# A change to a kernel

A Trainium2 kernel in raw Bass. Each change is traced through the code before it is run; then its result is given, and at the end why.

## The inputs

From the reference program:

~~~python
D_MODEL = 1024
BATCH = 1
SEQ = 256
DEPTH = 1
NSA_HEADS = 8
NSA_KV_GROUPS = 2
NSA_REP = NSA_HEADS // NSA_KV_GROUPS
NSA_DH = 64
CMP_LEN = 32
CMP_STRIDE = 16
CMP_HIDDEN = 256
SLC_BLOCK = 64
SLC_TOP_N = 16
WINDOW = 512
NSA_Q_CHUNK = 64
MLA_HEADS = 8
MLA_Q_RANK = 256
MLA_KV_RANK = 128
MLA_NOPE = 64
MLA_ROPE = 32
MLA_V = 64
MLA_Q_BLOCK = 128
ROPE_THETA = 10000.0
T5_BUCKETS = 32
T5_MAX_DIST = 128
PEER_HEADS = 8
PEER_N_KEYS = 128
PEER_N_EXPERTS = PEER_N_KEYS * PEER_N_KEYS
PEER_KEY_DIM = 128
PEER_TOPK = 16
PEER_TOKEN_CHUNK = 128
NORM_EPS = 1e-6
MASK_VALUE = -1e30
FORCE_BONUS = 1e4
NSA_Q_COLS = NSA_HEADS * NSA_DH
NSA_KV_COLS = 6 * NSA_KV_GROUPS * NSA_DH
NSA_GATE_COLS = 3 * NSA_HEADS
MERGE_GATE_COLS = 2 * D_MODEL
IN_SPLITS = (NSA_Q_COLS, NSA_KV_COLS, NSA_GATE_COLS, MLA_Q_RANK, MLA_KV_RANK, MLA_ROPE, MERGE_GATE_COLS)
IN_COLS = sum(IN_SPLITS)
kernel_name = "hybrid_nsa_mla_peer_layer"
~~~

The reference program's inputs, by name, type and shape:

~~~text
x: float32 [1, 256, 1024]
ln_mix_g: float32 [1, 1024]
w_in: float32 [1, 1024, 3768]
nsa_cmp_pos_k: float32 [1, 32, 64]
nsa_cmp_pos_v: float32 [1, 32, 64]
nsa_cmp_k_w1: float32 [1, 2048, 256]
nsa_cmp_k_w2: float32 [1, 256, 64]
nsa_cmp_v_w1: float32 [1, 2048, 256]
nsa_cmp_v_w2: float32 [1, 256, 64]
mla_q_norm_g: float32 [1, 256]
mla_kv_norm_g: float32 [1, 128]
mla_w_uq: float32 [1, 256, 768]
mla_w_ukv: float32 [1, 128, 1024]
w_branch_nsa: float32 [1, 512, 1024]
w_branch_mla: float32 [1, 512, 1024]
w_out: float32 [1, 1024, 1024]
ln_ffn_g: float32 [1, 1024]
peer_w_query: float32 [1, 1024, 1024]
peer_sub_keys: float32 [1, 8, 2, 128, 64]
peer_u: float32 [1, 16384, 1024]
peer_v: float32 [1, 16384, 1024]
t5_bias: float32 [32, 8]
ln_final_g: float32 [1024]
~~~

## The kernel

This version passes the check below. Parts that the changes do not touch are left out, as marked.

~~~python
import math
from contextlib import ExitStack
import numpy as np
import concourse.bass as bass
from concourse import mybir
P = 128
T = 256
NT = T // P
D = 1024
KT = D // P
H = 8
G = 2
R = H // G
DH = 64
CMP_LEN, CMP_STRIDE, CMP_HID = 32, 16, 256
NC = (T - CMP_LEN) // CMP_STRIDE + 1
NC0 = (P - CMP_LEN) // CMP_STRIDE + 1
LP = CMP_LEN // 2
Q_RANK, KV_RANK, NOPE, ROPE = 256, 128, 64, 32
QK = NOPE + ROPE
BUCKETS, MAX_DIST = 32, 128
NK = 128
TOPK = 16
EPS = 1e-6
MASKED = -1e30
Q_COLS = H * DH
REST = 3 * H + Q_RANK + KV_RANK + ROPE
K0 = Q_COLS
# ... lines 29 to 44 stand in the diff
KH = KT // 2
def build(nc, x, g_fin, w_in, w1k, w1v, w_uq, w_ukv,
          w_bn, w_bm, w_out, w_query, keys_t, u_t, v_t, t5, one_hot, keep_pack, early_pack, out):
    fp32, u32 = mybir.dt.float32, mybir.dt.uint32
# ... lines 49 to 51 left out
    with ctx:
        def sb(name, shape, dt=fp32):
            return ctx.enter_context(nc.sbuf_tensor(name, shape, dt))
        def sem(name):
            return ctx.enter_context(nc.semaphore(name))
        def strided(base, dims):
            return bass.AP(base.tensor, base.offset, [base.ap[0], *dims])
        def bcast(ap, n):
            return ap.unsqueeze(len(ap.shape)).to_broadcast([*ap.shape, n])
        def spread(ap, n):
            return ap.unsqueeze(1).to_broadcast([ap.shape[0], n, *ap.shape[1:]])
        big = sb("big", [P, NK * T])
        keep = sb("keep", [P, KEEP + 16])
        before = ctx.enter_context(ExitStack())
# ... lines 66 to 72 left out
        t5S = early("t5S", [BUCKETS + 1, H])
        work = early("work", [P, 5280])
        early_in = early("early_in", [P, EARLY])
        at = [0]
        def part(base, offset, *dims):
            n = int(np.prod(dims))
            v_ = base[:, offset:offset + n]
            if len(dims) == 2:
                return v_.rearrange("p (a b) -> p a b", b=dims[1])
            if len(dims) == 3:
                return v_.rearrange("p (a b c) -> p a b c", b=dims[1], c=dims[2])
            return v_
        ep = [0]
        def e_(*dims):
            ep[0] += int(np.prod(dims))
            return part(early_in, ep[0] - int(np.prod(dims)), *dims)
        def w_(*dims):
            at[0] += int(np.prod(dims))
            return part(work, at[0] - int(np.prod(dims)), *dims)
        def keep_(n):
            at[0] += n
            return part(keep, at[0] - n, n)
        win = part(big, 0, KT, PART_A)
        wb = part(big, 0, 2, 4, D)
        mgT = part(big, 8192, 2 * KT, T)
        qn = part(big, 12288, NT, H * QK)
        MG = 13824
        mslot = [part(big, MG + s * 2048, KT, 256) for s in range(2)]
        biasM = part(big, 17920, H, T)
        onat = [part(big, 19968 + s * 1024, NT, H * DH) for s in range(2)]
        wuq = part(big, 22016, 2, H * QK)
        wukv = part(big, 22016 + 1536, H * 2 * DH)
        mqT = part(big, 24576, H, T)
        xs = part(big, 24576, NT, D)
        mergedT = part(big, 24576, KT, T)
# ... lines 108 to 114 stand in the diff
        wo = part(area, 0, KT, D)
        wq = part(big, MG, KT, D)
        keysT = part(big, 12288, H, NK)
        qpT = part(big, 8192, H, T)
# ... lines 119 to 132 left out
        yT = part(big, 0, KT, T)
        ynat = part(big, 2048, NT, D)
        sq_fin = part(big, 4096, D)
        gfin = part(big, 8192, D)
        xnT3 = part(xnT, 0, KT, T)
        h3 = part(h, 0, NT, D)
        identS, iotaS, iota16S = keep_(P), keep_(NK), keep_(TOPK)
# ... lines 140 to 146 stand in the diff
        qT = w_(R, T)
        kT = w_(2, T)
        Vn = w_(NT, 2 * P)
        rest = w_(NT, REST)
        E = w_(2, 2, T)
        cT = part(work, at[0] - 2 * 2 * T, 3, T)
        hTk, hTv = w_(2, G * NC), w_(2, H * NC)
        kcT = w_(NC)
        vcs = w_(DH)
        Ec = w_(2, H * NC)
# ... lines 157 to 162 left out
        VB = part(sq, 0, H * DH)
        rot = [part(sq, n * P, H, ROPE // 2) for n in range(4)]
        ohS = part(sq, 0, DIST)[0:BUCKETS + 1, :]
# ... lines 166 to 170 left out
        raw = sb("raw", [P, RING * D])
        hi, lo = sb("hi", [P, 2 * D], f32r), sb("lo", [P, 2 * D], f32r)
# ... lines 173 to 180 left out
        iotaB = sb("iotaB", [P, NK], bf16)
        xh, xl = sb("xh", [P, KT * T], f32r), sb("xl", [P, KT * T], f32r)
        A = [part(A_, s * TB * NK, TB, NK) for s in range(2)]
        B = [[part(b, s * TB * HALF, TB, HALF) for b in B_] for s in range(2)]
# ... lines 185 to 191 stand in the diff
            sem(n) for n in ("w1_in", "w2_in", "wu_in", "wb_in", "wo_in", "wq_in", "keys_in"))
        raw_in = [sem(f"raw_in{n}") for n in range(RING)]
        xh_ready, xl_ready = sem("xh_ready"), sem("xl_ready")
        hi_ready, lo_ready, half_used = sem("hi_ready"), sem("lo_ready"), sem("half_used")
        wh_ready, wl_ready = sem("wh_ready"), sem("wl_ready")
        out_done, gfin_in = sem("out_done"), sem("gfin_in")
        dve_chain, act_chain = sem("dve_chain"), sem("act_chain")
        rev_ps, rev_sb = sem("rev_ps"), sem("rev_sb")
        ssq_ready, ms_ready, root_ready, xs_ready = (sem(n) for n in ("ssq_ready", "ms_ready", "root_ready", "xs_ready"))
        xT_ps, xnT_act, xnT_dve = sem("xT_ps"), sem("xnT_act"), sem("xnT_dve")
        job_done, job_act, job_dve = sem("job_done"), sem("job_act"), sem("job_dve")
        c_ssq, c_ms, c_root, cn_ready, kr_ready, rope_ready = (
            sem(n) for n in ("c_ssq", "c_ms", "c_root", "cn_ready", "kr_ready", "rope_ready"))
        hid_ps, hid_ready, kc_ps, kc_ready, vb_ready = (sem(n) for n in ("hid_ps", "hid_ready", "kc_ps", "kc_ready", "vb_ready"))
        L_done, L_free, max_ready, E_ready = (sem(n) for n in ("L_done", "L_free", "max_ready", "E_ready"))
        cmp_sub, cmp_exp, cmp_ready = sem("cmp_sub"), sem("cmp_exp"), sem("cmp_ready")
# ... lines 208 to 213 stand in the diff
        oT_ps, oT_ready = sem("oT_ps"), sem("oT_ready")
        br_done, br_free, merged_ready = sem("br_done"), sem("br_free"), sem("merged_ready")
        h_ps, h_ready = sem("h_ps"), sem("h_ready")
        qp_done, qp_ready, s_done, s_ready = (sem(n) for n in ("qp_done", "qp_ready", "s_done", "s_ready"))
        best_sub, best_exp, picks_ready, pT_done, pT_ready = (
            sem(n) for n in ("best_sub", "best_exp", "picks_ready", "pT_done", "pT_ready"))
        gelu_done, ab_ready, g_done, w_done = (sem(n) for n in ("gelu_done", "ab_ready", "g_done", "w_done"))
# ... lines 221 to 233 stand in the diff
            return m // 8, m // 4 % 2, m % 4
        def group(n):
            return n if n < 2 else 2 + (n - 2) // 2
        def act_jobs_before(n):
            return sum(j not in DVE_JOBS for j in range(n))
        def dve_jobs_before(n):
            return sum(j in DVE_JOBS for j in range(n))
        def wait_job_evacuated(eng, n):
            if n in DVE_JOBS:
# ... lines 243 to 260 stand in the diff
            sp.dma_start(wukv, w_ukv).then_inc(wu_in, 16)
            def merge_chunk(c):
                if c >= 2:
                    sp.wait_ge(job_done, J_MG + c - 2 + 1)
                lo = MERGE0 + c * 256
                sp.dma_start(mslot[c % 2], w_in_t[:, :, lo:lo + 256]).then_inc(merge_in[c % 2], 16)
            merge_chunk(0)
            merge_chunk(1)
            sp.wait_ge(job_done, J_V + 1)
            sp.dma_start(wb[:, 0], w_bn.rearrange("(k p) c -> p k c", p=P)).then_inc(wb_in, 16)
            sp.dma_start(wb[:, 1], w_bm.rearrange("(k p) c -> p k c", p=P)).then_inc(wb_in, 16)
            sp.wait_ge(hid_ps, 1)
            sp.dma_start(wo, w_out.rearrange("(k p) c -> p k c", p=P)).then_inc(wo_in, 16)
            for c in range(2, 8):
                merge_chunk(c)
            sp.wait_ge(job_done, JOBS)
            sp.dma_start(keysT, keys_t).then_inc(keys_in, 16)
            sp.wait_ge(oT_ps, 4)
            sp.dma_start(wq, w_query.rearrange("(k p) c -> p k c", p=P)).then_inc(wq_in, 16)
            sp.wait_ge(h_ps, 4)
            def load(src, slot, n):
                sp.dma_start(raw[:, slot * D:(slot + 1) * D], src[n]).then_inc(raw_in[slot], 16)
            for s in range(RING):
                load(u_t, s, s)
            with sp.Fori(1, NK // RING) as it:
                for s in range(RING):
                    sp.wait_ge(lo_ready, (it * RING + s - RING + 1) * 2)
                    load(u_t, s, it * RING + s)
            with sp.Fori(0, NK // RING) as it:
                for s in range(RING):
                    sp.wait_ge(lo_ready, (it * RING + s + NK - RING + 1) * 2)
                    load(v_t, s, it * RING + s)
            for i in range(NT):
                sp.wait_ge(out_ready, i + 1)
                sp.dma_start(out[i * P:(i + 1) * P, :], ynat[:, i]).then_inc(out_done, 16)
# ... lines 296 to 303 stand in the diff
            pool.dma_start(biasM, bass.AP(rev_dram, P - 1, [[DIST - 1, P], [P * DIST, H], [1, T]])).then_inc(bias_in, 16)
            with pool.Fori(0, 2 * NK // RING) as it:
                for s in range(RING):
                    for f in range(2):
                        pool.wait_ge(hi_ready, (it * RING + s) * 2 + f + 1)
                        a, b = s * D + f * KH * P, s % 2 * D + f * KH * P
                        nc.gpsimd.tensor_tensor(lo[:, b:b + KH * P], raw[:, a:a + KH * P],
                                                as_f32(hi[:, b:b + KH * P]), ALU.subtract).then_inc(lo_ready, 1)
            pool.wait_ge(half_used, 4 * NK)
# ... lines 313 to 327 stand in the diff
            nc.scalar.activation(rstd[:, 0:NT], ssq[:, 0:NT], ACT.Sqrt).then_inc(root_ready, 1)
            def gained_transposes(first, gain, done):
                act.wait_ge(const_in, CONSTS * 16)
                for q in (0, 2):
                    act.wait_ge(xT_ps, first + q + 1)
                    for m in range(4):
                        k = q % 2 * 4 + m
                        last = nc.scalar.activation(xnT3[:, k, (q // 2) * P:(q // 2 + 1) * P],
# ... lines 336 to 344 stand in the diff
                if n in (J_Q0, J_Q1):
                    last = nc.scalar.copy(qT[:, 2 * n:2 * n + 2], b[:, :].rearrange("p (a t) -> p a t", t=T))
                elif n == J_K:
                    last = nc.scalar.copy(kT, b[:, :].rearrange("p (a t) -> p a t", t=T))
                elif n in (J_R0, J_R1):
                    last = nc.scalar.copy(rest[:, n - J_R0], b[:, 0:REST])
                elif n == J_V:
                    last = nc.scalar.copy(Vn, b[:, :].rearrange("p (i c) -> p i c", i=NT))
                elif n == J_C:
                    for k in range(2):
                        last = nc.scalar.activation(cT[:, k], b[:, k * T:(k + 1) * T], ACT.Copy, scale=qgS[:, k:k + 1])
                elif n == J_CR:
                    nc.scalar.activation(cT[:, 2], b[:, 0:T], ACT.Copy, scale=kvgS[:, 0:1])
                    last = nc.scalar.copy(mkT[NOPE:QK], spread(b[NOPE:QK, T:2 * T], H))
                elif n < J_VM:
                    k = 2 * (n - J_KN)
                    last = nc.scalar.copy(mkT[0:NOPE, k:k + 2], b[0:NOPE, :].rearrange("p (a t) -> p a t", t=T))
                elif n < J_QN:
                    last = nc.scalar.copy(Vm[:, n - J_VM], b[:, :])
                elif n < J_QT:
                    i, half = divmod(n - J_QN, 2)
# ... lines 366 to 374 left out
                if n == J_R1:
                    act.wait_ge(job_act, act_jobs_before(J_R1) + 1)
# ... lines 377 to 381 left out
                    nc.scalar.copy(rstd[:, 2:6], ssq[:, 2:6]).then_inc(c_ssq, 1)
# ... lines 383 to 389 left out
            act.wait_ge(rev_out, 16)
            nc.scalar.activation(hidS, ps[6][0:G * NC, :], ACT.Gelu).then_inc(hid_act, 1)
            for n in range(J_KN, J_QT):
                evacuate(n)
            act.wait_ge(hT_ps, 1)
            for hid in range(2):
                nc.scalar.copy(hTk[:, hid], ps[7][:, hid * 32:hid * 32 + G * NC])
                src = ps[7][:, (2 + hid) * 32:(2 + hid) * 32 + G * NC].rearrange("p (g c) -> p g c", g=G)
                last = nc.scalar.copy(hTv[:, hid].rearrange("p (g r c) -> p g r c", g=G, r=R),
                                      src.unsqueeze(2).to_broadcast([P, G, R, NC]))
            last.then_inc(hid_ready, 1)
            act.wait_ge(kc_ps, 1)
            for g in range(G):
                nc.scalar.copy(kcT[g * DH:(g + 1) * DH, :], ps[6][g * DH:(g + 1) * DH, g * NC:(g + 1) * NC])
            nc.scalar.copy(vcs[0:H * NC, :], ps[6][0:H * NC, 64:64 + DH]).then_inc(kc_ready, 1)
# ... lines 405 to 411 stand in the diff
                    e = Ec[:, n].rearrange("p (h c) -> p h c", c=NC)[:, :, 0:ncv]
                    nc.scalar.activation(e, e, ACT.Exp).then_inc(cmp_exp, 1)
                else:
                    br, i, pr = unit(n)
                    act.wait_ge(max_ready, n - 1)
                    for j in range(2):
                        e = E[:, n % 2, j, 0:(i + 1) * P]
# ... lines 419 to 438 stand in the diff
                    act.wait_ge(job_act, act_jobs_before(JOBS))
                nc.scalar.activation(m, m, ACT.Sigmoid).then_inc(sig_ready, 1)
            act.wait_ge(h_ready, 4)
            for i in range(NT):
                link(nc.scalar.activation(S[:, i].rearrange("p a b -> p (a b)")[:, 0:D], h3[:, i], ACT.Square, accum_out=ssq[:, i:i + 1]))
            nc.scalar.copy(rstd[:, 0:NT], ssq[:, 0:NT]).then_inc(ssq_ready, 1)
            act.wait_ge(ms_ready, 2)
            nc.scalar.activation(rstd[:, 0:NT], ssq[:, 0:NT], ACT.Sqrt).then_inc(root_ready, 1)
            gained_transposes(4, gffn, 2)
            for j in range(4):
                act.wait_ge(qp_done, j + 1)
                nc.scalar.copy(qpT[:, 2 * j:2 * j + 2], ps[j][:, :].rearrange("p (a t) -> p a t", t=T)).then_inc(qp_ready, 1)
            for q in range(2 * 4):
                i, f = divmod(q, 4)
                act.wait_ge(s_done, q + 1)
                nc.scalar.copy(S[:, i, 4 * f:4 * f + 4],
                               ps[(q + 4) % 8][:, :].rearrange("p (a t) -> p a t", t=NK)).then_inc(s_ready, 1)
            nc.scalar.copy(xh[:, :], xnT[:, :]).then_inc(xh_ready, 1)
            def split(c, slot, it, early_=False):
                act.wait_ge(raw_in[slot], (it + 1) * 16)
                for f in range(2):
# ... lines 460 to 462 left out
                    nc.scalar.copy(hi[:, b:b + KH * P], raw[:, a:a + KH * P]).then_inc(hi_ready, 1)
# ... lines 464 to 469 left out
            def split_w(c, s):
                nc.scalar.copy(wh[:, s % 2 * T:(s % 2 + 1) * T], big[:, ds(c * T, T)]).then_inc(wh_ready, 1)
# ... lines 472 to 518 left out
            nc.scalar.copy(rstd[:, 0:4], ssq[:, 0:4]).then_inc(f_ssq, 1)
# ... lines 520 to 522 left out
        def _(dve):
            chain = [0]
            vec = nc.vector
            def link(ins):
                chain[0] += 1
                ins.then_inc(dve_chain, 1)
                dve.wait_ge(dve_chain, chain[0])
            def self_wait(ins, sem_, count):
                ins.then_inc(sem_, 1)
                dve.wait_ge(sem_, count)
            def norm_scale(turn):
                dve.wait_ge(ssq_ready, turn + 1)
                vec.tensor_scalar(ssq[:, 0:NT], rstd[:, 0:NT], 1.0 / D, EPS, ALU.mult, ALU.add).then_inc(ms_ready, 1)
                dve.wait_ge(root_ready, turn + 1)
                link(vec.reciprocal(ssq[:, 0:NT], rstd[:, 0:NT]))
                for i in range(NT):
                    vec.tensor_scalar(xs[:, i], h3[:, i], ssq[:, i:i + 1], None, ALU.mult).then_inc(xs_ready, 1)
            def gained_transposes(first, gain):
                for q in (1, 3):
                    dve.wait_ge(xT_ps, first + q + 1)
                    for m in range(4):
                        k = q % 2 * 4 + m
# ... lines 545 to 551 stand in the diff
            dve.wait_ge(const_in, CONSTS * 16)
            gained_transposes(0, gmix)
# ... lines 554 to 570 stand in the diff
                vec.tensor_scalar(rest[:, i, CQ0:CKV0], rest[:, i, CQ0:CKV0], ssq[:, 2 + i:3 + i], None, ALU.mult)
                last = vec.tensor_scalar(rest[:, i, CKV0:KR0], rest[:, i, CKV0:KR0], ssq[:, 4 + i:5 + i], None, ALU.mult)
            last.then_inc(cn_ready, 1)
            def rotate(x1, x2, c, s, heads, y1, y2):
# ... lines 575 to 580 left out
                return vec.tensor_tensor(y2, t[2], t[3], ALU.add)
            HR = ROPE // 2
            last = rotate(rest[:, :, KR0:KR0 + HR], rest[:, :, KR0 + HR:KR0 + ROPE], cosS, sinS, NT,
                          kpad[:, :, NOPE:NOPE + HR], kpad[:, :, NOPE + HR:QK])
            last.then_inc(kr_ready, 1)
            for i in range(NT):
                dve.wait_ge(job_act, act_jobs_before(J_QN + 2 * i + 1) + 1)
# ... lines 588 to 592 left out
            vec.tensor_tensor(VB[0:H * NC, :].rearrange("p (h d) -> p h d", d=DH), spread(vcs[0:H * NC, :], H),
                              bcast(hmaskS[0:H * NC, :], DH), ALU.mult).then_inc(vb_ready, 1)
            dve.wait_ge(bias_in, 16)
# ... lines 596 to 599 left out
            def combine(gr):
                dve.wait_ge(O_done, gr + 1)
# ... lines 602 to 606 left out
                else:
                    br, i, quad = (gr - 2) // 4, gr // 2 % 2 ^ 1, gr % 2
                    hs, dst = slice(4 * quad, 4 * quad + 4), onat[br // 2]
                    link(vec.reciprocal(sc[:, gr, hs], sums[:, br * 2 + i, hs]))
                    o = (strided(bank[:, quad * DH:quad * DH + 1], [[P, 4], [1, DH]]) if br < 2 else
                         strided(bank[:, 0:1], [[2 * P, 2], [P + DH, 2], [1, DH]]))
                w = sc[:, gr, hs]
                if br < 2:
                    gate = rest[:, i, 0:3 * H].rearrange("p (h b) -> p b h", b=3)
                    link(vec.tensor_tensor(w, w, gate[:, 0 if gr < 2 else br + 1, hs], ALU.mult))
                d = dst[:, i, hs.start * DH:hs.stop * DH]
                nh = hs.stop - hs.start
                if gr < 2 or br == 2:
                    shape = (lambda z: z.rearrange("p (a b d) -> p a b d", b=2, d=DH)) if br == 2 else (
                        lambda z: z.rearrange("p (h d) -> p h d", d=DH))
                    wb_ = bcast(w.rearrange("p (a b) -> p a b", b=2) if br == 2 else w, DH)
                    self_wait(vec.tensor_tensor(shape(d), o, wb_, ALU.mult), O_free, gr + 1)
                else:
# ... lines 625 to 631 stand in the diff
                k0 = CMP_LEN - 1 + (P if n == 0 else 0)
                dve.wait_ge(L_done, n + 1)
                self_wait(vec.scalar_tensor_tensor(
                    e, ps[2 + n][:, 0:H * 16].rearrange("p (h c) -> p h c", c=16)[:, :, 0:ncv], DH ** -0.5,
                    strided(biasM[:, 0, k0:k0 + 1], [[T, H], [CMP_STRIDE, ncv]]), ALU.mult, ALU.add), L_free, n + 1)
                link(vec.tensor_reduce(csum[:, n], e, AX.X, ALU.max))
                vec.tensor_tensor(e, e, bcast(csum[:, n], ncv), ALU.subtract).then_inc(cmp_sub, 1)
                dve.wait_ge(cmp_exp, n + 1)
                link(vec.tensor_tensor(e, e, spread(cmaskS[:, n, 0:ncv], H), ALU.mult))
                link(vec.tensor_reduce(csum[:, n], e, AX.X, ALU.add))
                self_wait(vec.tensor_scalar(csum[:, n], csum[:, n], 1e-30, None, ALU.max), cmp_ready, n + 1)
            for n in range(2, UNITS):
                br, i, pr = unit(n)
# ... lines 645 to 651 left out
                self_wait(vec.scalar_tensor_tensor(e, lg, scale, bias, ALU.mult, ALU.add), L_free, n + 1)
# ... lines 653 to 658 left out
            for c in range(KT):
# ... lines 660 to 665 left out
                self_wait(vec.tensor_tensor(mergedT[:, c], tmp[:, 0:T], tmp[:, T:2 * T], ALU.add), merged_ready, c + 1)
            for q in range(4):
# ... lines 668 to 670 left out
                last = vec.tensor_tensor(hh, hh, ps[q][:, :], ALU.add).then_inc(h_ready, 1)
# ... lines 672 to 676 left out
            for i in range(NT):
# ... lines 678 to 696 left out
                vec.tensor_tensor(best[i], best[i], bcast(gsum, TOPK), ALU.subtract).then_inc(best_sub, 1)
# ... lines 698 to 708 left out
            for i in range(NT):
# ... lines 710 to 712 left out
                self_wait(vec.tensor_tensor(picks[2][:, i].rearrange("p (h k) -> p h k", h=H), best[i], bcast(gsum, TOPK),
# ... lines 714 to 722 left out
            def spread_picks(it, s, half):
# ... lines 724 to 726 left out
                if not (half == 0 and isinstance(it, int) and it == 0 and s == 0):
                    dve.wait_ge(ab_ready, n + half * STEPS)
                vec.tensor_tensor(a, spread(iotaB[:, :], TB), bcast(i1T[:, tok], NK), ALU.is_equal)
                vec.tensor_tensor(b, spread(iotaB[:, half * HALF:(half + 1) * HALF], TB),
                                  bcast(i2T[:, tok], HALF), ALU.is_equal).then_inc(b_marked, 1)
                dve.wait_ge(b_marked, n + (half * STEPS + 1))
# ... lines 733 to 735 left out
            def weigh(it, s, half):
                n = it * UNROLL + s
                w = bigT[:, ds(n * TB, TB), half * HALF:(half + 1) * HALF]
                dve.wait_ge(g_done, n + (half * STEPS + 1))
# ... lines 740 to 780 left out
            link(vec.tensor_tensor(ssq[:, 4:6], strided(rstd[:, 0:1], [[2, NT]]), strided(rstd[:, 1:2], [[2, NT]]), ALU.add))
            vec.tensor_scalar(ssq[:, 4:6], ssq[:, 4:6], 1.0 / D, EPS, ALU.mult, ALU.add).then_inc(f_ms, 1)
# ... lines 783 to 785 left out
            for i in range(NT):
                for f in range(2):
                    c = slice(f * 512, (f + 1) * 512)
# ... lines 789 to 791 left out
        @block.tensor
        def _(pe):
            def mm(o, lhsT, rhs, start=True, stop=True, **kw):
# ... lines 795 to 802 stand in the diff
                    i = q // 2
                    pe.wait_ge(xs_ready, turn * NT + i + 1)
                    for m in range(4):
                        k = q % 2 * 4 + m
# ... lines 807 to 820 stand in the diff
                    pe.wait_ge(win_in[0], 16)
                    for j in range(2):
                        r = 2 * n + j
                        last = project(b[:, j * T:(j + 1) * T],
                                       lambda k: win[:, k, r * P:(r + 1) * P])
                elif n == J_K:
                    pe.wait_ge(win_in[1], 16)
# ... lines 828 to 839 stand in the diff
                            last = mm(b[:, i * T:(i + 1) * T], xnT3[:, k, i * P:(i + 1) * P], win[:, k, V0:REST0],
                                      start=k == 0, stop=k == KT - 1)
                elif n in (J_R0, J_R1):
                    pe.wait_ge(win_in[2], 16)
                    i = n - J_R0
                    for k in range(KT):
                        last = mm(b[:, 0:REST], xnT3[:, k, i * P:(i + 1) * P], win[:, k, REST0:CK0],
                                  start=k == 0, stop=k == KT - 1)
                elif n == J_C:
# ... lines 849 to 853 left out
                elif n == J_CR:
# ... lines 855 to 858 left out
                elif n < J_VM:
                    pe.wait_ge(wu_in, 32)
                    wait_job_evacuated(pe, J_CR)
                    for j in range(2):
                        hd = 2 * (n - J_KN) + j
                        last = mm(b[0:NOPE, j * T:(j + 1) * T], wukv[:, hd * 2 * DH:hd * 2 * DH + NOPE], cT[:, 2])
                elif n < J_QN:
                    i = n - J_VM
                    last = mm(b[:, :].rearrange("p (h d) -> p h d", d=DH), cT[:, 2, i * P:(i + 1) * P],
                              wukv.rearrange("p (h c) -> p h c", c=2 * DH)[:, :, NOPE:2 * DH])
                elif n < J_QT:
                    i, half = divmod(n - J_QN, 2)
                    for k in range(2):
                        last = mm(b[:, 0:384], cT[:, k, i * P:(i + 1) * P], wuq[:, k, half * 384:(half + 1) * 384],
                                  start=k == 0, stop=k == 1)
                elif n < J_MG:
                    pe.wait_ge(rope_ready, NT)
                    i, quad = divmod(n - J_QT, 2)
                    for j in range(4):
                        hd = quad * 4 + j
                        last = transpose(b[0:QK, j * P:(j + 1) * P], qn[:, i, hd * QK:(hd + 1) * QK])
# ... lines 880 to 892 stand in the diff
                              start=l == 0, stop=l == LP - 1)
            last.then_inc(hid_ps, 1)
            for n in range(J_KN, J_VM):
                job(n)
            pe.wait_ge(hid_act, 1)
            for m in range(4):
                last = transpose(ps[7][:, m * 32:m * 32 + G * NC], hidS[:, m * P:(m + 1) * P])
            last.then_inc(hT_ps, 1)
            for n in range(J_VM, J_QT):
                job(n)
            pe.wait_ge(hid_ready, 1)
            for hid in range(2):
                mm(ps[6][:, 0:G * NC], w2kS[:, hid], hTk[:, hid],
                   start=hid == 0, stop=hid == 1)
            for hid in range(2):
                last = mm(ps[6][0:H * NC, 64:64 + DH], hTv[:, hid], w2vS[:, hid], start=hid == 0, stop=hid == 1)
            last.then_inc(kc_ps, 1)
            pe.wait_ge(kc_ready, 1)
            def logits(n):
# ... lines 912 to 914 left out
                if n < 2:
                    for hd in range(H):
                        g, r = divmod(hd, R)
                        rows = slice(g * DH, (g + 1) * DH)
                        last = mm(b[:, hd * 16:hd * 16 + NC], qT[rows, r, n * P:(n + 1) * P], kcT[rows, :])
# ... lines 920 to 922 left out
                else:
                    br, i, pr = unit(n)
                    w = (i + 1) * P
                    for j in range(2):
                        hd = 2 * pr + j
                        o = b[:, j * T:j * T + w]
                        if br < 2:
                            g, r = divmod(hd, R)
                            rows = slice(g * DH, (g + 1) * DH)
                            last = mm(o, qT[rows, r, i * P:(i + 1) * P], kT[rows, br, 0:w])
# ... lines 933 to 938 stand in the diff
                if n < 2:
                    pe.wait_ge(cmp_ready, n + 1)
                    last = transpose(ps[4 + n][0:H * NC, 0:P], Ec[:, n])
                else:
                    br, i, pr = unit(n)
# ... lines 944 to 948 left out
                            last = transpose(ps[4 + n % 2][:, c:c + P], E[:, n % 2, j, k * P:(k + 1) * P])
                last.then_inc(T_done, 1)
                if n + 2 < UNITS:
# ... lines 952 to 959 stand in the diff
                    pe.wait_ge(O_free, gr - 1)
                pe.wait_ge(eT_ready, n + 1)
                b = ps[6 + gr % 2]
                if n < 2:
                    pe.wait_ge(vb_ready, 1)
                    last = mm(b[:, :], eT[n % 2][0:H * NC, 0:P], VB[0:H * NC, :])
                else:
                    for j in range(2):
                        hd = 2 * pr + j
                        for k in range(i + 1):
                            c = (j * (i + 1) + k) * P
                            val = Vn[:, k, br * P:(br + 1) * P] if br < 2 else Vm[:, k, hd // 2 * P:(hd // 2 + 1) * P]
                            last = mm(b[:, hd % 4 * P:(hd % 4 + 1) * P], eT[n % 2][:, c:c + P], val, start=k == 0, stop=k == i)
                last.then_inc(V_done, 1)
# ... lines 974 to 985 stand in the diff
                if c >= 2:
                    pe.wait_ge(br_free, c - 1)
                for m in range(2):
                    last = project(ps[c % 2 + 4][:, m * T:(m + 1) * T], lambda k: wb[:, m, k, c * P:(c + 1) * P], 4,
                                   oT[:, 4 * m:4 * m + 4])
                last.then_inc(br_done, 1)
            pe.wait_ge(wo_in, 16)
            pe.wait_ge(merged_ready, KT)
            for q in range(4):
                i, f = divmod(q, 2)
                for k in range(KT):
                    last = mm(ps[q][:, :], mergedT[:, k, i * P:(i + 1) * P], wo[:, k, f * 512:(f + 1) * 512],
                              start=k == 0, stop=k == KT - 1)
# ... lines 999 to 1010 left out
            for q in range(2 * 4):
# ... lines 1012 to 1014 left out
                for m in range(4):
                    side, hd = divmod(4 * f + m, H)
                    rows = slice(side * DH, (side + 1) * DH)
# ... lines 1018 to 1039 left out
            def pick_weights(it, s, half):
                n = it * UNROLL + s
                pe.wait_ge(ab_ready, n + (half * STEPS + 1))
                if not (half == 0 and isinstance(it, int) and it == 0):
                    pe.wait_ge(w_done, n + (half * STEPS - 1))
# ... lines 1045 to 1099 left out
def constants():
# ... lines 1101 to 1103 left out
    half = BUCKETS // 2
# ... lines 1105 to 1108 left out
    one_hot = (np.arange(BUCKETS + 1)[:, None] == bucket[None, :]).astype(f)
    inv = f(10000.0) ** (-np.arange(0, ROPE, 2, dtype=f) / f(ROPE))
    ang = (np.arange(T, dtype=f)[:, None] * inv[None, :]).astype(f)
    tiles = lambda a: np.ascontiguousarray(a.reshape(NT, P, -1).transpose(1, 0, 2)).astype(f)
    keys, p = np.arange(T), np.arange(P)[:, None]
    causal = np.where(P + p - keys[None, :] >= 0, f(0), f(MASKED)).astype(f)
    ends = np.arange(NC) * CMP_STRIDE + CMP_LEN - 1
    return {
        "ident": np.eye(P, dtype=f),
        "one_hot": one_hot,
        "cos": tiles(np.cos(ang)), "sin": tiles(np.sin(ang)),
        "causal": causal,
        "cmp_mask": tiles((np.arange(T)[:, None] >= ends[None, :]).astype(f)),
        "head_mask": np.concatenate([np.repeat(np.eye(H, dtype=f), NC, axis=0), np.zeros((P - H * NC, H), f)]),
        "iota": np.tile(np.arange(NK, dtype=f), (P, 1)),
        "iota16": np.tile(np.arange(TOPK, dtype=f), (P, 1)),
    }
def kernel(**inputs):
    import concourse.bacc as bacc
# ... lines 1128 to 1142 stand in the diff
    pack = lambda *z: np.concatenate([t.reshape(P, -1) for t in z], axis=1)
    arrays = {
        "x": a["x"].reshape(T, D),
        "g_fin": a["ln_final_g"],
# ... lines 1147 to 1151 left out
        "keys_t": a["peer_sub_keys"][0].transpose(1, 3, 0, 2).reshape(P, H, NK),
        "u_t": a["peer_u"][0].reshape(NK, NK, KT, P).transpose(1, 3, 2, 0).reshape(NK, P, KT * NK),
        "v_t": a["peer_v"][0].reshape(NK, NK, D).transpose(1, 0, 2),
        "t5": np.concatenate([a["t5_bias"], np.full((1, H), MASKED, np.float32)]),
        "one_hot": c["one_hot"],
        "keep_pack": pack(c["ident"], c["iota"], c["iota16"], cols(a["ln_mix_g"][0]), cols(a["ln_ffn_g"][0])),
        "early_pack": pack(pos(a["nsa_cmp_pos_k"][0]), pos(a["nsa_cmp_pos_v"][0]), cols(a["mla_q_norm_g"][0]),
# ... lines 1159 to 1169 left out
~~~

## The check

Each version is built for the chip and then run in the instruction-level simulator with its race detector on. The run must end, and the outputs must be finite and agree with the reference within bounds. A version can fail by a data race, a semaphore race, a deadlock, NaN or inf, wrong values, a read of memory that it has not written, or a refusal by the build. The simulator fills memory that was never written with NaN and refuses most reads of bytes that still belong to an earlier tile.

## Change 1, to the kernel above

~~~diff
--- before.py
+++ after.py
@@ -29,16 +29,15 @@
 V0 = K0 + 2 * P
 REST0 = V0 + 2 * P
 CK0 = REST0 + REST
-CV0 = CK0 + 2 * P
-MERGE0 = CV0 + 2 * P
-PART_A = CV0
+MERGE0 = CK0 + 2 * P
+PART_A = MERGE0
 CQ0, CKV0, KR0 = 3 * H, 3 * H + Q_RANK, 3 * H + Q_RANK + KV_RANK
 DIST = T + P - 1
 RING = 4
 TB = 8
 HALF = NK // 2
 KEEP = P + NK + TOPK + 2 * KT
-EARLY = 2 * LP + 3 + NT * ROPE + NT * NC + H + 2 * P + 2 * DH + T
+EARLY = 4 * LP + 3 + NT * ROPE + NT * NC + H + 2 * P + 2 * DH + T
 STEPS = HALF // 2
 UNROLL = RING // 2
 LOOPS = STEPS // UNROLL
@@ -108,7 +107,6 @@
         mkT = part(big, 26624, H, T)
         Vm = part(big, 28672, NT, H * DH)
         oT = part(big, 29696, 2 * 4, T)
-        wcv = part(big, 29696, KT, 2 * P)
         blkT = part(big, 31744, 2, LP, G * NC)
         tmp = part(big, 31744, H * DH)
         w1 = part(area, 0, 2, LP, CMP_HID)
@@ -140,7 +138,7 @@
         gmix, gffn = keep_(KT), keep_(KT)
         assert at[0] == KEEP
         ssq, rstd = keep_(8), keep_(8)
-        posS, qgS, kvgS, cosS, sinS = e_(2, LP), e_(2), e_(1), e_(NT, ROPE // 2), e_(NT, ROPE // 2)
+        posS, qgS, kvgS, cosS, sinS = e_(4, LP), e_(2), e_(1), e_(NT, ROPE // 2), e_(NT, ROPE // 2)
         cmaskS, hmaskS, w2kS, w2vS, causalS = e_(NT, NC), e_(H), e_(2, P), e_(2, DH), e_(T)
         assert ep[0] == EARLY
         at[0] = 0
@@ -185,7 +183,8 @@
         as_f32 = lambda ap: ap.bitcast(fp32)
         rev_dram = nc.dram_tensor("bias_by_distance", [H, P, DIST], fp32, kind="Internal")
         ps = [ctx.enter_context(nc.psum_tensor(f"ps{n}", [P, 512], fp32)) for n in range(8)]
-        x_in, const_in, t5_in, bias_in, rev_out = (sem(n) for n in ("x_in", "const_in", "t5_in", "bias_in", "rev_out"))
+        x_in = [sem(f"x_in{n}") for n in range(NT)]
+        const_in, t5_in, bias_in, rev_out = (sem(n) for n in ("const_in", "t5_in", "bias_in", "rev_out"))
         win_in = [sem(f"win_in{n}") for n in range(4)]
         merge_in = [sem(f"merge_in{n}") for n in range(2)]
         w1_in, w2_in, wu_in, wb_in, wo_in, wq_in, keys_in = (
@@ -208,6 +207,7 @@
         T_done, eT_ready, V_done, O_done, O_free = (sem(n) for n in ("T_done", "eT_ready", "V_done", "O_done", "O_free"))
         b_marked = sem("b_marked")
         hid_act, hT_ps = sem("hid_act"), sem("hT_ps")
+        onat_ready = sem("onat_ready")
         sig_ready = sem("sig_ready")
         half_logits = sem("half_logits")
         gate_ready = sem("gate_ready")
@@ -221,13 +221,13 @@
         y_act, y_dve, yn_done, f_ssq, f_ms, f_root, out_ready = (
             sem(n) for n in ("y_act", "y_dve", "yn_done", "f_ssq", "f_ms", "f_root", "out_ready"))
         CONSTS = 2
-        (J_Q0, J_Q1, J_K, J_R0, J_R1, J_CK, J_CV, J_V, J_C, J_CR, J_KN) = range(11)
+        (J_Q0, J_Q1, J_K, J_R0, J_R1, J_CK, J_V, J_C, J_CR, J_KN) = range(10)
         J_VM = J_KN + 4
         J_QN = J_VM + 2
         J_QT = J_QN + 4
         J_MG = J_QT + 4
         JOBS = J_MG + 8
-        DVE_JOBS = (J_CK, J_CV)
+        DVE_JOBS = (J_CK,)
         UNITS = 2 + 3 * NT * H // 2
         def unit(n):
             m = n - 2
@@ -243,18 +243,22 @@
                 eng.wait_ge(job_dve, dve_jobs_before(n) + 1)
             else:
                 eng.wait_ge(job_act, act_jobs_before(n) + 1)
-        def fill_jobs(n):
+        def fill_job(n):
             if n < 4:
-                return [J_QT + n]
-            return [J_MG + n - 4] if n < 12 else []
+                return J_QT + n, None
+            return (J_MG + (n - 4) // 2, n % 2) if n < 20 else (None, None)
         block = ctx.enter_context(nc.Block())
         @block.sync
         def _(sp):
             w_in_t = w_in.rearrange("(k p) c -> p k c", p=P)
-            sp.dma_start(h3, x.rearrange("(i p) d -> p i d", p=P)).then_inc(x_in, 16)
+            for i in range(NT):
+                sp.dma_start(h3[:, i], x[i * P:(i + 1) * P]).then_inc(x_in[i], 16)
+            sp.dma_start(keep[:, 0:KEEP], keep_pack).then_inc(const_in, 16)
+            sp.dma_start(t5S[:, :], t5).then_inc(t5_in, 16)
+            sp.dma_start(ohS, one_hot).then_inc(t5_in, 16)
+            sp.dma_start(early_in[:, :], early_pack).then_inc(const_in, 16)
             for n, (a, b) in enumerate(((0, K0), (K0, REST0), (REST0, PART_A))):
                 sp.dma_start(win[:, :, a:b], w_in_t[:, :, a:b]).then_inc(win_in[n], 16)
-            sp.dma_start(wcv, w_in_t[:, :, CV0:MERGE0]).then_inc(win_in[3], 16)
             sp.dma_start(w1[:, 0], w1k.rearrange("(k p) c -> p k c", p=P)).then_inc(w1_in, 16)
             sp.dma_start(w1[:, 1], w1v.rearrange("(k p) c -> p k c", p=P)).then_inc(w1_in, 16)
             sp.dma_start(wuq, w_uq.rearrange("(k p) c -> p k c", p=P)).then_inc(wu_in, 16)
@@ -296,8 +300,6 @@
             sp.wait_ge(out_done, NT * 16)
         @block.gpsimd
         def _(pool):
-            pool.dma_start(t5S[:, :], t5).then_inc(t5_in, 16)
-            pool.dma_start(ohS, one_hot).then_inc(t5_in, 16)
             pool.wait_ge(rev_sb, 1)
             pool.dma_start(rev_dram.ap(), spread(revS, P)).then_inc(rev_out, 16)
             pool.wait_ge(rev_out, 16)
@@ -313,15 +315,13 @@
             pool.dma_start(gfin, g_fin.partition_broadcast(P)).then_inc(gfin_in, 16)
         @block.scalar
         def _(act):
-            act.dma_start(keep[:, 0:KEEP], keep_pack).then_inc(const_in, 16)
-            act.dma_start(early_in[:, :], early_pack).then_inc(const_in, 16)
             chain = [0]
             def link(ins):
                 chain[0] += 1
                 ins.then_inc(act_chain, 1)
                 act.wait_ge(act_chain, chain[0])
-            act.wait_ge(x_in, 16)
-            for i in range(NT):
+            for i in range(NT):
+                act.wait_ge(x_in[i], 16)
                 link(nc.scalar.activation(xs[:, i], h3[:, i], ACT.Square, accum_out=ssq[:, i:i + 1]))
             nc.scalar.copy(rstd[:, 0:NT], ssq[:, 0:NT]).then_inc(ssq_ready, 1)
             act.wait_ge(ms_ready, 1)
@@ -336,9 +336,9 @@
                                                     ps[2 + q][:, m * P:(m + 1) * P], ACT.Copy,
                                                     scale=gain[:, k:k + 1])
                     last.then_inc(xnT_act, 1)
+            gained_transposes(0, gmix, 0)
             act.wait_ge(rev_ps, 1)
             nc.scalar.copy(revS, ps[6][0:H, 0:DIST]).then_inc(rev_sb, 1)
-            gained_transposes(0, gmix, 0)
             def evacuate(n):
                 b = ps[n % 2]
                 act.wait_ge(job_done, n + 1)
@@ -405,7 +405,7 @@
             for i in range(NT):
                 last = nc.scalar.activation(rest[:, i, 0:3 * H], rest[:, i, 0:3 * H], ACT.Exp, scale=-1.0)
             last.then_inc(gate_ready, 1)
-            for n in range(UNITS):
+            def exponentials(n):
                 if n < 2:
                     act.wait_ge(cmp_sub, n + 1)
                     ncv = NC0 if n == 0 else NC
@@ -419,20 +419,29 @@
                         last = nc.scalar.activation(e, e, ACT.Exp, bias=nmx[:, n - 2, j:j + 1],
                                                     accum_out=sums[:, br * 2 + i, 2 * pr + j:2 * pr + j + 1])
                     last.then_inc(E_ready, 1)
+            def output_transposes(q):
+                act.wait_ge(oT_ps, q + 1)
+                nc.scalar.copy(oT[:, (q // 2) * 4:(q // 2) * 4 + 4, (q % 2) * P:(q % 2 + 1) * P],
+                               ps[q][:, :].rearrange("p (a t) -> p a t", t=P)).then_inc(oT_ready, 1)
+            exponentials(0)
+            for n in range(UNITS):
                 act.wait_ge(T_done, n + 1)
                 if n >= 2:
                     act.wait_ge(V_done, n - 1)
                 if n < 2:
                     nc.scalar.copy(eT[n % 2][0:H * NC, 0:P], ps[4 + n % 2][0:H * NC, 0:P]).then_inc(eT_ready, 1)
                 else:
-                    w = 2 * (i + 1) * P
+                    w = 2 * (unit(n)[1] + 1) * P
                     nc.scalar.copy(eT[n % 2][:, 0:w], ps[4 + n % 2][:, 0:w]).then_inc(eT_ready, 1)
-                for j in fill_jobs(n):
+                if n + 1 < UNITS:
+                    exponentials(n + 1)
+                j, half = fill_job(n)
+                if half != 0 and j is not None:
                     evacuate(j)
-            for q in range(4):
-                act.wait_ge(oT_ps, q + 1)
-                nc.scalar.copy(oT[:, (q // 2) * 4:(q // 2) * 4 + 4, (q % 2) * P:(q % 2 + 1) * P],
-                               ps[q][:, :].rearrange("p (a t) -> p a t", t=P)).then_inc(oT_ready, 1)
+                if n in (22, 23):
+                    output_transposes(n - 22)
+            output_transposes(2)
+            output_transposes(3)
             for c in range(KT):
                 m = strided(mgT[:, c, 0:1], [[KT * T, 2], [1, T]])
                 if c == 0:
@@ -545,7 +554,8 @@
                         last = vec.tensor_scalar(xnT3[:, k, (q // 2) * P:(q // 2 + 1) * P],
                                                  ps[2 + q][:, m * P:(m + 1) * P], gain[:, k:k + 1], None, ALU.mult)
                     last.then_inc(xnT_dve, 1)
-            dve.wait_ge(x_in, 16)
+            dve.wait_ge(x_in[0], 16)
+            dve.wait_ge(x_in[1], 16)
             norm_scale(0)
             vec.memset(kpad, 0.0)
             vec.memset(Ec, 0.0)
@@ -554,17 +564,17 @@
             dve.wait_ge(c_ssq, 1)
             vec.tensor_scalar(ssq[:, 2:4], rstd[:, 2:4], 1.0 / Q_RANK, EPS, ALU.mult, ALU.add)
             vec.tensor_scalar(ssq[:, 4:6], rstd[:, 4:6], 1.0 / KV_RANK, EPS, ALU.mult, ALU.add).then_inc(c_ms, 1)
-            for n, jb in enumerate(DVE_JOBS):
-                dve.wait_ge(job_done, jb + 1)
+            dve.wait_ge(job_done, J_CK + 1)
+            for kv in range(2):
                 for par in range(2):
-                    rows = slice(par * DH, (par + 1) * DH)
                     for g in range(G):
-                        o = g * T + par
+                        o = kv * T + par
+                        rows = slice(g * DH, (g + 1) * DH)
                         last = vec.tensor_tensor(
-                            blkT[rows, n, :, g * NC:(g + 1) * NC],
-                            strided(ps[jb % 2][rows, o:o + 1], [[2, LP], [CMP_STRIDE, NC]]),
-                            bcast(posS[rows, n], NC), ALU.add)
-                last.then_inc(job_dve, 1)
+                            blkT[par * DH:(par + 1) * DH, kv, :, g * NC:(g + 1) * NC],
+                            strided(ps[J_CK % 2][rows, o:o + 1], [[2, LP], [CMP_STRIDE, NC]]),
+                            bcast(posS[rows, 2 * kv + par], NC), ALU.add)
+            last.then_inc(job_dve, 1)
             dve.wait_ge(c_root, 1)
             link(vec.reciprocal(ssq[:, 2:6], rstd[:, 2:6]))
             for i in range(NT):
@@ -625,7 +635,7 @@
                     t = tmp[:, 0:nh * DH]
                     self_wait(vec.tensor_tensor(t.rearrange("p (h d) -> p h d", d=DH), o, bcast(w, DH), ALU.mult),
                               O_free, gr + 1)
-                    link(vec.tensor_tensor(d, d, t, ALU.add))
+                    self_wait(vec.tensor_tensor(d, d, t, ALU.add), onat_ready, gr - 1)
             for n in range(2):
                 ncv = NC0 if n == 0 else NC
                 e = Ec[:, n].rearrange("p (h c) -> p h c", c=NC)[:, :, 0:ncv]
@@ -795,8 +805,6 @@
                 return nc.tensor.matmul(o, lhsT, rhs, start=start, stop=stop, **kw)
             def transpose(o, a):
                 return nc.tensor.transpose(o, a, identS[0:a.shape[0], 0:a.shape[0]])
-            pe.wait_ge(t5_in, 32)
-            mm(ps[6][0:H, 0:DIST], t5S[:, :], ohS).then_inc(rev_ps, 1)
             def transpose_xs(turn):
                 pe.wait_ge(const_in, CONSTS * 16)
                 for q in range(4):
@@ -807,14 +815,16 @@
                         last = transpose(ps[2 + q][:, m * P:(m + 1) * P], xs[:, i, k * P:(k + 1) * P])
                     last.then_inc(xT_ps, 1)
             transpose_xs(0)
+            pe.wait_ge(t5_in, 32)
+            mm(ps[6][0:H, 0:DIST], t5S[:, :], ohS).then_inc(rev_ps, 1)
             pe.wait_ge(xnT_act, 2)
             pe.wait_ge(xnT_dve, 2)
             def project(o, weight, n=KT, rhs=xnT3):
                 for k in range(n):
                     last = mm(o, weight(k), rhs[:, k], start=k == 0, stop=k == n - 1)
                 return last
-            def job(n):
-                if n >= 2:
+            def job(n, half=None):
+                if n >= 2 and half != 1:
                     wait_job_evacuated(pe, n - 2)
                 b = ps[n % 2]
                 if n in (J_Q0, J_Q1):
@@ -828,12 +838,10 @@
                     for j in range(2):
                         c = K0 + j * P
                         last = project(b[:, j * T:(j + 1) * T], lambda k: win[:, k, c:c + P])
-                elif n in (J_CK, J_CV):
-                    pe.wait_ge(win_in[2 + n - J_CK], 16)
-                    src, lo = (win, CK0) if n == J_CK else (wcv, 0)
-                    for g in range(G):
-                        c = lo + g * P
-                        last = project(b[:, g * T:(g + 1) * T], lambda k: src[:, k, c:c + P])
+                elif n == J_CK:
+                    for kv in range(2):
+                        c = CK0 + kv * P
+                        last = project(b[:, kv * T:(kv + 1) * T], lambda k: win[:, k, c:c + P])
                 elif n == J_V:
                     for i in range(NT):
                         for k in range(KT):
@@ -880,13 +888,13 @@
                 else:
                     c = n - J_MG
                     pe.wait_ge(merge_in[c % 2], 16 * (c // 2 + 1))
-                    for j in range(2):
-                        last = project(b[:, j * T:(j + 1) * T], lambda k: mslot[c % 2][:, k, j * P:(j + 1) * P])
-                last.then_inc(job_done, 1)
+                    last = project(b[:, half * T:(half + 1) * T], lambda k: mslot[c % 2][:, k, half * P:(half + 1) * P])
+                if half != 0:
+                    last.then_inc(job_done, 1)
             for n in range(J_KN):
                 job(n)
             pe.wait_ge(w1_in, 32)
-            pe.wait_ge(job_dve, 2)
+            pe.wait_ge(job_dve, 1)
             for kv in range(2):
                 for l in range(LP):
                     last = mm(ps[6][0:G * NC, kv * CMP_HID:(kv + 1) * CMP_HID], blkT[:, kv, l], w1[:, kv, l],
@@ -933,6 +941,10 @@
                         else:
                             last = mm(o, mqT[0:QK, hd, i * P:(i + 1) * P], mkT[0:QK, hd, 0:w])
                 last.then_inc(L_done, 1)
+            def transpose_outputs(q):
+                for m in range(4):
+                    last = transpose(ps[q][:, m * P:(m + 1) * P], onat[q // 2][:, q % 2, m * P:(m + 1) * P])
+                last.then_inc(oT_ps, 1)
             logits(0)
             logits(1)
             for n in range(UNITS):
@@ -952,8 +964,14 @@
                     if unit(n + 2)[0] == 2:
                         wait_job_evacuated(pe, J_QT + 3)
                     logits(n + 2)
-                for j in fill_jobs(n):
-                    job(j)
+                j, half = fill_job(n)
+                if j is not None:
+                    job(j, half)
+                if n == 22:
+                    pe.wait_ge(onat_ready, 8)
+                    wait_job_evacuated(pe, JOBS - 1)
+                if n in (22, 23):
+                    transpose_outputs(n - 22)
                 gr = group(n)
                 first = n < 2 or n % 2 == 0
                 if first and gr >= 2:
@@ -974,12 +992,9 @@
                 if n < 2 or n % 2:
                     pe.wait_ge(V_done, n + 1)
                     pe.sem_inc(O_done, 1)
-            pe.wait_ge(O_free, 14)
-            wait_job_evacuated(pe, JOBS - 1)
-            for q in range(4):
-                for m in range(4):
-                    last = transpose(ps[q][:, m * P:(m + 1) * P], onat[q // 2][:, q % 2, m * P:(m + 1) * P])
-                last.then_inc(oT_ps, 1)
+            for q in (2, 3):
+                pe.wait_ge(O_free, 12 if q == 2 else 14)
+                transpose_outputs(q)
             pe.wait_ge(oT_ready, 4)
             pe.wait_ge(wb_in, 32)
             for c in range(KT):
@@ -1128,15 +1143,14 @@
     from concourse.bass_utils import run_bass_kernel_spmd
     a = {k: np.asarray(val) for k, val in inputs.items()}
     cols = lambda g: g.reshape(-1, P).T
-    pos = lambda g: g.reshape(LP, 2 * DH).T
+    pos = lambda g: np.concatenate([g.reshape(LP, 2, DH).transpose(2, 1, 0)] * G)
     w = a["w_in"][0]
     kv = w[:, Q_COLS:Q_COLS + 6 * P].reshape(D, 6, G, DH)
-    twice = lambda z: np.stack([z, z], axis=2).reshape(D, 2 * P)
     end = Q_COLS + 6 * P
     w_in = np.concatenate([
         w[:, :Q_COLS].reshape(D, G, R, DH).transpose(0, 2, 1, 3).reshape(D, Q_COLS),
         kv[:, 2].reshape(D, P), kv[:, 4].reshape(D, P), kv[:, 3].reshape(D, P), kv[:, 5].reshape(D, P),
-        w[:, end:end + REST], twice(kv[:, 0]), twice(kv[:, 1]), w[:, end + REST:]], axis=1)
+        w[:, end:end + REST], kv[:, 0].reshape(D, P), kv[:, 1].reshape(D, P), w[:, end + REST:]], axis=1)
     w2k = a["nsa_cmp_k_w2"][0]
     c = constants()
     rows = lambda z: z.reshape(2, P, -1).transpose(1, 0, 2)
~~~

### Trace

1. Hunks in order.
- Constants: `MERGE0 = CK0 + 2 * P`, `PART_A = MERGE0`, `EARLY` uses `4 * LP`.
- Views: `wcv` removed; `posS` becomes `e_(4, LP)`.
- Semaphores: `x_in` becomes a list; `onat_ready` is new.
- Jobs: `J_CV` removed, `DVE_JOBS = (J_CK,)`; `fill_job` returns a job and a half.
- SP queue: x in two DMAs; the const and t5 DMAs move here from the ACT and Pool queues.
- ACT: per-tile x waits; rev copy after `gained_transposes`; `exponentials(n + 1)` after the eT copy; `output_transposes` 0 and 1 at n = 22, 23.
- DVE: both x waits; the block evacuation rewritten; `onat_ready` replaces a link.
- PE: rev matmul after the x transposes; half jobs; early output transposes into ps[0], ps[1].
- Host: `pos` and `w_in` repacked.

2. Layout. K0 = 512, V0 = 768, REST0 = 1024, REST = 24+256+128+32 = 440, CK0 = 1464, PART_A = 1720. The old CV0 was also 1720, so `win` spans 8×1720 = 13760, below MG = 13824. The host now places 128 k columns and 128 v columns at CK0 and the merge columns at 1720, which matches `MERGE0`. `EARLY` is 64+3+64+30+8+256+128+256; the `e_` calls add 64+2+1+32+32+30+8+256+128+256. Both are 809, so the assert holds. Growth is 128 bytes per partition.

3. Does the compressed block get the right values? J_CK projects `c = CK0 + kv * P` into `b[:, kv * T:(kv + 1) * T]`, so row g·64+d holds group g. DVE reads rows `g * DH`, offset `kv * T + par`, steps 2 and 16: the largest time is 1+30+224 = 255, inside T. It writes `blkT[par * DH:(par + 1) * DH, kv, :, g * NC:(g + 1) * NC]`, the same place as before. `pos` gives [d, par, l], repeated for both groups, and k then v gives index `2 * kv + par`. All shapes are [64, 16, 15]. Values agree.

4. Is a DVE operand on partitions 0–63 with output on 64–127 legal? The Trainium skill's VectorE page tracks an instruction's input start quadrant and output start quadrant separately, so the two may differ. Only one input is in PSUM, and the one SBUF input (`posS[rows, ...]`) starts on the PSUM input's partitions; the two-SBUF-input hang condition does not arise.

5. Waits lost with `J_CV`. J_CK no longer waits on `win_in[2]`, but J_R0, two jobs earlier on the same queue, executes `pe.wait_ge(win_in[2], 16)`. Jobs become J_CK = 5, J_V = 6, J_C = 7, J_CR = 8, J_KN = 9, J_VM = 13, J_QN = 15, J_QT = 19, J_MG = 23, JOBS = 31. Bank parity flips for later jobs, yet every writer and evacuator uses `n % 2`. J_C waits for J_CK with `job_dve` ≥ 1, and the hidden matmul waits `job_dve` 1; the last of the eight DVE writes increments it, and that engine's queue is strict FIFO. DVE evacuates J_CK before it makes `cn_ready`, so the waits form no cycle. `wb` overwrites win after `job_done` ≥ 7, the end of J_V, the last printed reader of `win`.

6. Startup. ACT waits `x_in[i]` per tile, and DVE waits both before `norm_scale(0)`. `const_in` still has two DMAs and waits of 32; `t5_in` likewise. PE does the four groups of transposes, then waits t5 and writes ps[6]; ACT drains its groups of them first and then takes `rev_ps`. PE's next wait is `xnT_act` 2, which ACT supplies before the rev copy. `ohS` lies in `sq`; the DVE writes there (`rot` and `VB`) follow a `job_done` wait, and PE issued the rev matmul before any job. The later ps[6] hidden matmul is behind job evacuations that ACT performs after the rev copy. Ordered.

7. Half jobs. n = 4 gives (J_MG, 0), n = 5 gives (J_MG, 1), n = 19 gives (30, 1), n = 20 gives None. Half 0 waits for the evacuation of job j−2; half 1, which fills the other 256 columns of that bank, skips it because half 0 has already made that wait on the same queue. Half 1's start clears only bits, and half 0's group is complete, so its data survives. `job_done` rises only after half 1, and ACT evacuates only then. Chunk c+2 still waits for job c's end.

8. ACT reordering: can moving `exponentials(n + 1)` before the evacuation lock anything? The eT copy of n comes first, so V(n) needs nothing newer. exp(n+1) needs DVE's max for n+1, whose logits PE issued at n−1. Of the evacuations, a job at n waits only for that of job j−2, made at iteration n−2 or earlier, after exp(n−1); PE has already met E_ready for n by then. For n = 1, exp(1) waits `cmp_sub` 2, needing logits(1), issued before the loop. No cycle. `w` now takes `unit(n)[1]`, so the nested function's local `i` is not missed.

9. Early output transposes. At n = 22 PE waits `onat_ready` 8. `combine` raises it to gr−1 for gr = 2..9, all the updates to onat[0]; gr 0 and 1 came earlier on DVE. Could this wait lock, since the DVE lines that call `combine` are partly left out? In the same iteration PE already waits `O_free` ≥ 11 for group 12, meaning combine(10), with only `wait_job_evacuated(pe, JOBS - 1)` and output transposes between. ACT reaches `output_transposes(0)` after exp(23), as far as it could formerly go before T_done 24. The new wait is therefore weaker.

10. Banks and bytes for those transposes. ps[0] last held job 30 and ps[1] job 29; `wait_job_evacuated(pe, JOBS - 1)` covers both, and ACT evacuated job 30 in iteration 19. ACT writes oT at 29696–31744, while Vm ends at 29696 and `tmp` starts at 31744, so live Vm and combine scratch are untouched. The removed `wcv` was the other printed tenant.

11. Remaining transposes. q = 2 waits `O_free` 12 (groups 10, 11: tile 0) and q = 3 waits 14. Their ps[2], ps[3] were last read by DVE for units 24, 25, before E_ready for those units, on which PE depended. `oT_ps` reaches 4 only after q = 3, so the `wq` DMA over onat stays safe. `oT_ready` 4 still guards ps[0..3] before the h matmuls.

12. No fault followed from the printed lines. The riskiest new access is PE's read of onat[0] and write of ps[0] while units still run; `pe.wait_ge(onat_ready, 8)` and `wait_job_evacuated(pe, JOBS - 1)` close it. Unseen lines leave a small doubt about SBUF space and aliases. The forecast is a pass.

Verdict before the run: it passes the check (chance of passing: 86 in 100).

### Result

The version deadlocked.

~~~text
DeadlockException: Deadlock detected!
simulate(): machine quiescent with 59 timeline(s) still parked — deadlock:
  core 0 I-1320: parked on SemWait { wait: SyncWait { sync_type: semaphore, id: 144, ant_name: Some("job_act"), wait_mode: sem_ge_imm, wait_value: Some(16), wait_reg: None }, receive_overhead_ns: 7 }
  core 0 I-224: parked on SemWait { wait: SyncWait { sync_type: semaphore, id: 125, ant_name: Some("hi_ready"), wait_mode: sem_ge_reg, wait_value: None, wait_reg: Some("Pool_tmp_221") }, receive_overhead_ns: 35 }
  core 0 I-2670: parked on SemWait { wait: SyncWait { sync_type: semaphore, id: 144, ant_name: Some("job_act"), wait_mode: sem_ge_imm, wait_value: Some(16), wait_reg: None }, receive_overhead_ns: 29 }
[cut]
~~~

## Trying a fix

Two timelines wait for `job_act` 16; the message is cut after one on `hi_ready`. With `DVE_JOBS = (5,)`, 16 means job 16 evacuated: PE wants it before job 18, DVE after `J_QN + 1`. In `job(n, half=None)`, the change made `half` a parameter and guards the increment with `if half != 0`, but the `J_QN` branch still executes `i, half = divmod(n - J_QN, 2)`. Jobs 15 and 17 get 0 and raise no `job_done`. After job 16 the count is 16, so ACT evacuates only job 15 and then waits for 17. Job 17 adds nothing and PE stops before job 18: a cycle. Every `J_QN` job must signal once. Renaming that branch's local keeps `half` None; the other printed branches of `job` do not reassign it, and `evacuate` takes no `half` parameter.

~~~diff
--- before.py
+++ after.py
@@ -876,7 +876,7 @@
                               wukv.rearrange("p (h c) -> p h c", c=2 * DH)[:, :, NOPE:2 * DH])
                 elif n < J_QT:
-                    i, half = divmod(n - J_QN, 2)
+                    i, part_ = divmod(n - J_QN, 2)
                     for k in range(2):
-                        last = mm(b[:, 0:384], cT[:, k, i * P:(i + 1) * P], wuq[:, k, half * 384:(half + 1) * 384],
+                        last = mm(b[:, 0:384], cT[:, k, i * P:(i + 1) * P], wuq[:, k, part_ * 384:(part_ + 1) * 384],
                                   start=k == 0, stop=k == 1)
                 elif n < J_MG:
~~~

Jobs 15 to 18 then each add one to `job_done`, so ACT's waits for 16 to 19 are met and `job_act` reaches 16 for PE and DVE. Merge jobs still signal only after half 1, giving 31 in all. The rename takes no space and adds no wait. The remaining risk is a second fault in code that the deadlock kept from running: half-bank jobs, reordered exponentials or early output transposes. Their printed waits appear sufficient. Chance of passing: 85 in 100.

The patched version passed the check.

One detail of the account before the patch is wrong: the message is cut after the second `job_act` line, and the `hi_ready` line stands between the two. The pass confirms the cause: with `half` left None for the `J_QN` jobs, the cycle is gone, and no second fault showed behind it in the simulator; the patched version was not run on a chip. The patch cures the fault by restoring the missing increments. It adds no wait and gives up no overlap and no part of the change. The printed branches of `job` show no other place to mend.

## Why change 1 failed

The deciding rule is Python's name binding, read from the code: an assignment to a parameter inside a function replaces it for the rest of that call, whatever the caller passed. Before change 1 the same divmod line was harmless, because `last.then_inc(job_done, 1)` stood without a condition and `half` only chose columns of `wuq`. By this code the semaphore stays short on a chip as well, so a chip would hang (not run).

The trace in hindsight. Step 7 stopped too early. What it says holds for the merge jobs, where `job_done` does rise only after half 1, but it treated `half` as carrying only the values from `fill_job`. It never followed calls without a half through all branches of `job`.

The branch `i, half = divmod(n - J_QN, 2)` was printed above the changed tail. Step 5 listed J_QN = 15 and J_QT = 19 but counted no increments of `job_done` across them. Step 8 concluded that there was no cycle having examined only the unit loop, which PE never reached.

Step 11 also claimed that ps[2] and ps[3] serve units 24 and 25; the bank choice for units from 2 on is in left-out lines, so that was an assumption. The patched version keeps that order and passed the check. Step 12's sentence that no fault followed from the printed lines is false: the overwriting branch, the gated increment and the waits that close the cycle are all printed.

To carry over. When a function gains a parameter that gates a semaphore increment, search every branch of its body for an assignment to that name, and count the increments for callers that use the default.
